# A change to a kernel

A Trainium2 kernel in raw Bass. Each change is traced through the code before it is run; then its result is given, and at the end why.

## The inputs

From the reference program:

~~~python
D_MODEL = 1024
BATCH = 1
SEQ = 1024
DEPTH = 1
N_MEM = 256
ML_HEADS = 4
ML_DIM = 1024
ML_HEAD_DIM = ML_DIM // ML_HEADS
ML_CHUNK = 128
HG_EXPAND = 128
HG_DIM = 1024
HG_HEADS = HG_DIM // HG_EXPAND
HG_VDIM = HG_DIM // HG_HEADS
HG_CHUNK = 64
X_HEADS = 4
X_HEAD_DIM = D_MODEL // X_HEADS
D_FF = 2816
CONV_W = 3
EPS = 1e-6
IN_SPLITS = (2 * ML_DIM, ML_DIM, ML_DIM, 4 * ML_HEADS,
             HG_DIM, HG_DIM, HG_DIM, HG_DIM, HG_DIM,
             D_MODEL, D_MODEL)
IN_DIM = 4 * ML_DIM + 4 * ML_HEADS + 5 * HG_DIM + 2 * D_MODEL
kernel_name = "hybrid_mlstm_hgrn2_gated_merge_encoder"
_drawn_inputs = setup_inputs
def setup_inputs(seed: int = 0) -> dict:
    key = jax.random.key(seed)
    ks = jax.random.split(key, 26)
    f32 = jnp.float32
    def nrm(k, shape, scale):
        return jax.random.normal(k, shape, f32) * scale
    def gain(k, shape):
        return 1.0 + 0.02 * jax.random.normal(k, shape, f32)
    fbias_mask = jnp.array([0.0, 1.0, 0.0, 1.0], f32)[:, None]
    ml_gate_b = (fbias_mask * jnp.linspace(3.0, 6.0, ML_HEADS, dtype=f32)[None, :])[None] \
        + nrm(ks[6], (DEPTH, 4, ML_HEADS), 0.1)
    return {
        "x": nrm(ks[0], (BATCH, SEQ, D_MODEL), 1.0),
        "mem": nrm(ks[1], (BATCH, N_MEM, D_MODEL), 1.0),
        "norm_mix_g": gain(ks[2], (DEPTH, D_MODEL)),
        "w_in": nrm(ks[3], (DEPTH, D_MODEL, IN_DIM), D_MODEL ** -0.5),
        "ml_conv_w": nrm(ks[4], (DEPTH, CONV_W, 2 * ML_DIM), CONV_W ** -0.5),
        "ml_conv_b": nrm(ks[5], (DEPTH, 2 * ML_DIM), 0.02),
        "ml_gate_b": ml_gate_b,
        "ml_norm_g": gain(ks[7], (DEPTH, ML_DIM)),
        "hg_lb": nrm(ks[8], (2, DEPTH + 1, HG_DIM), 0.1),
        "hg_norm_g": gain(ks[9], (DEPTH, HG_DIM)),
        "w_branch_m": nrm(ks[10], (DEPTH, ML_DIM, D_MODEL), ML_DIM ** -0.5),
        "w_branch_h": nrm(ks[11], (DEPTH, HG_DIM, D_MODEL), HG_DIM ** -0.5),
        "w_out": nrm(ks[12], (DEPTH, D_MODEL, D_MODEL), D_MODEL ** -0.5),
        "norm_x_g": gain(ks[13], (DEPTH, D_MODEL)),
        "norm_mem_g": gain(ks[14], (DEPTH, D_MODEL)),
        "w_q_x": nrm(ks[15], (DEPTH, D_MODEL, D_MODEL), D_MODEL ** -0.5),
        "w_kv_x": nrm(ks[16], (DEPTH, D_MODEL, 2 * D_MODEL), D_MODEL ** -0.5),
        "w_o_x": nrm(ks[17], (DEPTH, D_MODEL, D_MODEL), D_MODEL ** -0.5),
        "norm_ffn_g": gain(ks[18], (DEPTH, D_MODEL)),
        "w_up": nrm(ks[19], (DEPTH, D_MODEL, 2 * D_FF), D_MODEL ** -0.5),
        "ffn_conv_w": nrm(ks[20], (DEPTH, CONV_W, D_FF), CONV_W ** -0.5),
        "ffn_conv_b": nrm(ks[21], (DEPTH, D_FF), 0.02),
        "w_down": nrm(ks[22], (DEPTH, D_FF, D_MODEL), D_FF ** -0.5),
        "norm_final_g": gain(ks[23], (D_MODEL,)),
    }
def setup_inputs(seed=0):
    import zlib
    import numpy as np
    out = dict(_drawn_inputs(seed))
    spreads = {}
    factors = {'norm_mix_g': 3.933,
     'ml_conv_b': 64.0,
     'ml_norm_g': 21.671,
     'hg_lb': 8.0,
     'hg_norm_g': 8.0,
     'norm_x_g': 8.0,
     'norm_mem_g': 8.0,
     'norm_ffn_g': 14.424,
     'ffn_conv_b': 19.316,
     'norm_final_g': 8.441}
    for name, (base, spread) in spreads.items():
        noise = np.random.default_rng([zlib.crc32(name.encode()), seed]).standard_normal(out[name].shape)
        drawn = base * np.exp(spread * noise) if base else spread * noise
        out[name] = __import__('jax').numpy.asarray(drawn.astype(out[name].dtype))
    for name, factor in factors.items():
        out[name] = (out[name] * factor).astype(out[name].dtype)
    return out
~~~

## The kernel

This version passes the check below. Parts that the changes do not touch are left out, as marked.

~~~python
from contextlib import ExitStack
import concourse.bass as bass
from concourse import mybir
ALU = mybir.AluOpType
ACT = mybir.ActivationFunctionType
F32 = mybir.dt.float32
F32R = mybir.dt.float32r
U8 = mybir.dt.uint8
AX_X = mybir.AxisListType.X
P = 128
D = 1024
T = 1024
M = 256
KT = D // P
NT = T // P
HALF = T // 2
BC = 256
FF = 2816
EPS = 1e-6
ML_HEADS, HG_HEADS, X_HEADS = 4, 8, 4
XN = 6
LEVELS = 7
ROWS = 36
BWD = 32
GATE_COL = 4096
HG_T_COL, HG_N_COL, MERGE_COL = 4112, 7184, 9232
class Blk:
    def __init__(self, base, i=0, step=0):
        self.base, self.i, self.step = base, i, step
        self.slot = base % 2
    def ahead(self, k):
        return Blk(self.base + k, self.i, self.step)
    def count(self, k=0):
        return self.i * self.step + (self.base + 1 + k) if self.step else self.base + 1 + k
    def slot_dmas(self):
        c = 16 * (self.base // 2 + 1)
        return self.i * (8 * self.step) + c if self.step else c
    def unit(self, u, k=0):
        c = FIRST_UNITS + 4 * (self.base - k - KV - 1) + u + 1
        return self.i * (4 * self.step) + c if self.step else c
# ... lines 41 to 44 left out
B_ML = B_HGN + 8
B_GATE = B_ML + 16
B_BRANCH = B_GATE + 8
# ... lines 48 to 53 left out
class Group:
# ... lines 55 to 66 left out
    def unit(self, half, u, offset=0):
        return self.times(8, FIRST_UNITS + 4 * (B_FF - KV - 1 + half) + 8 * offset + u + 1)
class Line:
    def __init__(self, eng, sem):
        self.eng, self.sem, self.n = eng, sem, 0
# ... lines 72 to 75 left out
    def free(self, ins):
        self.n += 1
        ins.then_inc(self.sem, 1)
# ... lines 79 to 81 left out
def signal(eng, ins, sem, value):
    ins.then_inc(sem, 1)
    eng.wait_ge(sem, value)
def view(t, off, *dims):
    a = t[:]
    return bass.AP(a.tensor, off, [list(a.ap[0])] + [list(d) for d in dims])
def at(i, n):
    return slice(i, i + n) if isinstance(i, int) else bass.ds(i, n)
def half_view(t, h, n=T):
    return view(t, h * n // 2, [n + n // 2 - h * n, 2], [1, n // 2])
def half_chunks(t, h):
    return view(t, h * HALF, [T + HALF - h * T, 2], [P, NT // 2], [1, P])
def level_tot(l):
    return sum(2 * (T >> k) for k in range(1, l))
def build(nc, A, out):
# ... lines 97 to 100 left out
    with ExitStack() as ctx:
        def sb(name, shape, dt=F32, c=ctx):
            return c.enter_context(nc.sbuf_tensor(name, shape, dt))
        def sem(name):
            return ctx.enter_context(nc.semaphore(name))
# ... lines 106 to 108 left out
        rowsD = dram("decay_rows", [2, ROWS, T])
        hT = dram("hg_T", [3072, T])
        hN = dram("hg_N", [T, 2048])
        mT = dram("ml_T", [2048, T])
        mN = dram("ml_N", [T, 2048])
        mgT = dram("merge_gates_T", [2048, T])
        yT_d = dram("branch_T", [2048, T])
# ... lines 116 to 121 left out
        ident = sb("ident", [P, P])
        lmask = sb("lmask", [P, LEVELS, P], U8)
        cmask = sb("cmask", [P, 2, P])
# ... lines 125 to 137 left out
        cols = sb("cols", [P, 3, NT, 2, ML_HEADS])
        decb = sb("decb", [P, NT, 2, ML_HEADS])
        hcol = sb("hcol", [P, 2, NT, 2])
        icol = sb("icol", [P, 2, NT])
        hdec = sb("hdec", [P, NT, 2])
# ... lines 143 to 154 left out
        a_hi = sb("a_hi", [P, KT, T], F32R)
        with ExitStack() as c:
            a_raw = sb("a_raw", [P, KT, T], F32, c)
        a_lo = sb("a_lo", [P, KT, T], F32R)
# ... lines 159 to 174 left out
            lmask_f = sb("lmask_f", [P, LEVELS, P], F32, c)
        with ExitStack() as c:
# ... lines 177 to 206 stand in the diff
                b_raw = sb("b_raw", [P, KT, T], F32, c1)
            b_lo = sb("b_lo", [P, KT, T], F32R, c)
# ... lines 209 to 227 left out
        ps = ctx.enter_context(nc.psum_tensor("ps", [P, 8, 512], F32))
        psw = ps[:, :, :].rearrange("p b n -> p (b n)")
        const_ld, param_ld, g2_ld, ones_done, col_tr, col_ready, col_done, w_ld0 = [
            sem(n) for n in ("const_ld", "param_ld", "g2_ld", "ones_done", "col_tr", "col_ready", "col_done", "w_ld0")]
        w_ld1, w_hi, w_lo, unit_done, ev_done, st0, st1, kv_st0 = [
# ... lines 233 to 237 left out
        dve_line, pool_line, h_qld, h_vld, h_sig, h_init, h_lv, h_upd = [
            sem(n) for n in ("dve_line", "pool_line", "h_qld", "h_vld", "h_sig", "h_init", "h_lv", "h_upd")]
        h_updy, h_yc, h_pred, h_diag, h_kdt, h_kd, h_u, h_s = [
            sem(n) for n in ("h_updy", "h_yc", "h_pred", "h_diag", "h_kdt", "h_kd", "h_u", "h_s")]
        h_o, h_ss, h_sq, h_rs, h_gate, h_silu, h_y, h_yt = [
            sem(n) for n in ("h_o", "h_ss", "h_sq", "h_rs", "h_gate", "h_silu", "h_y", "h_yt")]
        h_ytc, h_st, conv_rd, conv_sig, conv_st, m_kt, m_kn, m_sel = [
            sem(n) for n in ("h_ytc", "h_st", "conv_rd", "conv_sig", "conv_st", "m_kt", "m_kn", "m_sel")]
        m_sc, m_arg, m_exp, m_p, m_kw, m_qw, m_in, m_hm = [
            sem(n) for n in ("m_sc", "m_arg", "m_exp", "m_p", "m_kw", "m_qw", "m_in", "m_hm")]
        m_uf, m_ub, m_c, m_ss, m_rs, m_q_ld, m_k_ld, m_one = [
            sem(n) for n in ("m_uf", "m_ub", "m_c", "m_ss", "m_rs", "m_q_ld", "m_k_ld", "m_one")]
        m_e_ld = [sem("m_e_ld%d" % k) for k in range(2)]
        m_w_ld = [sem("m_w_ld%d" % k) for k in range(2)]
        m_og, m_y, m_yt, m_ytc, m_st, op_hi, op_lo, gt_ld0 = [
            sem(n) for n in ("m_og", "m_y", "m_yt", "m_ytc", "m_st", "op_hi", "op_lo", "gt_ld0")]
        gt_ld1, gt_sig, br_done, br_st0, br_st1, kx_ld, a_sc, a_mx = [
            sem(n) for n in ("gt_ld1", "gt_sig", "br_done", "br_st0", "br_st1", "kx_ld", "a_sc", "a_mx")]
        a_exp, a_nrm, a_tr, a_pt, a_att, a_ev, a_st, acc_ld = [
            sem(n) for n in ("a_exp", "a_nrm", "a_tr", "a_pt", "a_att", "a_ev", "a_st", "acc_ld")]
        f_conv, f_gelu, f_mul, f_hi, f_lo, f_dn, f_acc, fin_sq = [
# ... lines 259 to 266 stand in the diff
        res_add = sem("res_add")
        w_ld, st, kv_st, nld = (w_ld0, w_ld1), (st0, st1), (kv_st0, kv_st1), (nld0, nld1)
# ... lines 269 to 272 left out
        def _(sp):
            for t, name in ((ident, "c_ident"), (lmask_f, "c_lmask"), (cmask, "c_cmask"),
                            (sel8, "c_sel8"), (greset, "c_reset")):
                sp.dma_start(t[:], A[name]).then_inc(const_ld, 16)
            def weights(b, src):
                if b.step or b.base >= 2:
                    sp.wait_ge(w_lo, b.count(-2))
# ... lines 280 to 286 left out
            for w, (name, t) in enumerate(NORM0):
# ... lines 288 to 294 left out
                src = mem if name == "mem" else x
                sp.dma_start(nb["xt"][:, w % 2], src[t * P:(t + 1) * P, :]).then_inc(nld[w % 2], 16)
# ... lines 297 to 301 left out
            with sp.Fori(0, 8) as i:
                for j, col in ((0, 0), (1, 2048)):
                    c = sp.snap(i * BC + col)
                    weights(Blk(B_ML + j, i, 2), w_in[:, :, at(c, BC)])
            stream(B_GATE, 8, MERGE_COL)
            wbh, wbm = wk("w_branch_h"), wk("w_branch_m")
# ... lines 308 to 313 stand in the diff
            wup = wk("w_up")
            raw_dn = raw[:, :, :].rearrange("p s (k n) -> p s k n", k=2)
# ... lines 316 to 318 left out
            def down_weights(g, before):
                b, r = g.down(before), g.times(BC, -before * BC)
                sp.wait_ge(w_lo, b.count(-2))
                rows_ = A["w_down"][0][at(r if isinstance(r, int) else sp.snap(r), BC), :]
                sp.dma_start(raw_dn[:, b.slot], rows_.rearrange("(k p) n -> p k n", p=P)).then_inc(w_ld[b.slot], 16)
# ... lines 324 to 336 left out
        def _(pool):
# ... lines 338 to 373 left out
            pool.dma_start(rowsD[0], gbc[:]).then_inc(rows_st, 16)
            pool.wait_ge(grow_act, 2)
            pool.dma_start(rowsD[1], gw[:, 0]).then_inc(rows_st, 16)
            pool.wait_ge(st[0], 16 * 13)
            pool.wait_ge(st[1], 16 * 12)
# ... lines 379 to 381 left out
            def load_q(h):
                for k in range(3):
                    r = h * P + k * D if isinstance(h, int) else pool.snap(h * P + k * D)
                    pool.dma_start(qfb[:, k], hT[at(r, P), :]).then_inc(h_qld, 16)
            def load_v(h):
# ... lines 387 to 404 stand in the diff
                signal(pool, pool.tensor_tensor(rstd[:, 1], rstd[:, 1], negh[:].to_broadcast([P, 8]), ALU.pow), h_rs, h + 1)
# ... lines 406 to 411 stand in the diff
            load_v(0)
            hg_pool(0, False)
# ... lines 414 to 445 stand in the diff
                pool.wait_ge(m_sel, j + 1)
                for s in range(NT):
                    jump = NT - 1 - 2 * s
                    if s:
                        if s == 1:
                            pool.wait_ge(m_q_ld, j * 16 + 16)
                        if s in (1, NT // 2):
                            pool.wait_ge(m_w_ld[s // 4], j * 32 + 32)
                        if s >= 3:
                            pool.wait_ge(m_in, j * NT + s - 1)
                        pool.tensor_tensor(view(qw, s % 2 * 4 * P, [2 * P, 2], [P, 2], [1, P]),
                                           view(mq, s * P, [jump * P, 2], [T, 2], [1, P]),
                                           view(wrow, s * P, [T + jump * P, 2], [0, 2], [1, P]), ALU.mult).then_inc(m_qw, 1)
                    if s < NT - 1:
                        if s >= 2:
                            pool.wait_ge(m_ub, j * (NT - 1) + s - 1)
                        pool.tensor_tensor(kw[:, s % 2], view(kN, s * BC, [jump * BC, 2], [1, BC]),
                                           view(hcol, 2 * NT + 2 * s, [2 * jump + 1, 2], [0, BC]), ALU.mult).then_inc(m_kw, 1)
                    if s == 0:
                        if not first:
                            pool.wait_ge(m_st, j * 16)
# ... lines 467 to 473 stand in the diff
                        pool.wait_ge(m_qw, j * (NT - 1) + NT // 2 - 1)
# ... lines 475 to 481 stand in the diff
                    load_mv(j + 1)
                pool.wait_ge(m_ss, j + 1)
                line(pool.tensor_tensor(rstd[:, 1], ss[:, 1], per_ml[:].to_broadcast([P, 8]), ALU.mult))
                line(pool.tensor_tensor(rstd[:, 1], rstd[:, 1], eps_col[:].to_broadcast([P, 8]), ALU.add))
# ... lines 486 to 490 left out
            def operand_loads(dst, src, tiles, loaded):
                for k in tiles:
                    pool.dma_start(dst[:, k], src[k * P:(k + 1) * P, :]).then_inc(loaded[k], 16)
            def gate_loads(q):
# ... lines 495 to 505 stand in the diff
                if q >= 2:
                    pool.wait_ge(br_done, q - 1)
# ... lines 508 to 510 left out
            pool.wait_ge(unit_done, Blk(B_BRANCH + 6).unit(3))
            operand_loads(a_raw, mergedT, range(KT - 2), a_ld)
            pool.wait_ge(unit_done, Blk(B_BRANCH + 7).unit(3))
# ... lines 514 to 517 left out
            pool.dma_start(na["gb"][:], A["norm_x_g"].to_broadcast([P, D])).then_inc(g2_ld, 16)
# ... lines 519 to 537 left out
        def _(act):
# ... lines 539 to 551 left out
            def norm_sq(w, bufs):
                if w < 10:
                    act.wait_ge(nld[w % 2], 16 * (w // 2 + 1))
                    src = bufs["xt"][:, w % 2]
                else:
                    t = (w - 10) % NT
                    act.wait_ge(res_add, 16 * ((w - 10) // NT) + 12 + t // 2 + 1)
                    src = acc[:, t]
# ... lines 560 to 568 left out
            def kv_out(n):
# ... lines 570 to 573 left out
                dst = kxT_d[n * BC:(n + 1) * BC, :] if n < 4 else vx_d[:, (n - 4) * BC:(n - 3) * BC]
# ... lines 575 to 644 left out
            def next_gates(h):
                act.wait_ge(h_qld, h * 48 + 48)
# ... lines 647 to 652 stand in the diff
                col = act.snap(h * BC) if step else 0
                row = act.snap(h * P + D) if step else D
                split_hi(bN)
                def level_keys(l):
                    if l == 0:
                        act.wait_ge(h_keys, h + 1)
                        if step:
                            act.wait_ge(h_st, h * 16)
# ... lines 661 to 703 left out
                act.wait_ge(h_o, h + 1)
# ... lines 705 to 707 left out
                act.wait_ge(h_yt, h + 1)
                if not last:
                    next_queries(h + 1)
                signal(act, act.activation(Yc[:], psw[:, 3072:4096], ACT.Copy, scale=gcol[:, 0:1]), h_ytc, h + 1)
# ... lines 712 to 717 stand in the diff
                raw_block(Blk(B_HGN + j), put_n(hN, j * BC), (16 * (13 + j), 16 * (12 + j)))
            hg_act(0, 0)
# ... lines 720 to 732 stand in the diff
                rowg = [[act.snap(j * (2 * BC) + k * BC + c * P) if step else k * BC + c * P for c in range(2)] for k in range(2)]
                rowy = act.snap(j * BC) if step else 0
                def gate_unit(k):
                    blk, u = b[k // 4], k % 4
                    c = u // 2
                    if u % 2 == 0:
                        act.wait_ge(st[c], j * 32 + 16 * (29 - c + k // 4))
                    act.wait_ge(unit_done, blk.unit(u))
                    signal(act, act.activation(ev[:, u], ps[:, u % 2], ACT.Copy), ev_done, blk.unit(u))
                    if u % 2:
                        act.dma_start(mgT[at(rowg[k // 4][c], P), :].rearrange("p (u n) -> p u n", u=2),
                                      ev[:, 2 * c:2 * c + 2]).then_inc(st[c], 16)
                def squares(s):
                    act.wait_ge(m_hm, j * NT + s + 1)
# ... lines 747 to 754 left out
                for s in range(NT - 1):
                    if s == 1:
                        split_hi(b[1])
                    if s == 5:
# ... lines 759 to 802 stand in the diff
                if n == 0:
                    for k in range(KT):
                        operand_hi(KT + k, b_hi, b_raw)
# ... lines 806 to 808 left out
                for c in range(2):
                    act.wait_ge(gt_ld[q % 2], 16 * (q // 2 + 1))
                    signal(act, act.activation(gt[:, q % 2], gt[:, q % 2], ACT.Sigmoid), gt_sig, q + 1)
                    if n == 0:
                        act.wait_ge(st[c], 16 * (37 - c))
# ... lines 814 to 834 left out
            for j in range(X_HEADS):
# ... lines 836 to 838 left out
                for t in range(NT + 1):
                    r = 8 * j + t
                    if t < NT:
# ... lines 842 to 844 left out
                        signal(act, act.activation(pr[:, r % 2], ps[:, 4 + r % 2, 0:M], ACT.Exp, bias=mx[:, r % 2, 1:2],
                                                   scale=BC ** -0.5, accum_out=mx[:, r % 2, 2:3]), a_exp, r + 1)
# ... lines 847 to 920 left out
        def _(dve):
# ... lines 922 to 925 left out
            def norm_mul(w, bufs):
# ... lines 927 to 931 left out
                src = bufs["xt"][:, w % 2] if w < 10 else acc[:, (w - 10) % NT]
                slot, first = (w % 2, 0) if w < 10 else ((w - 10) % NT % XN, 10 + (w - 10) // NT * NT)
# ... lines 934 to 1004 left out
            def hg_start(h):
# ... lines 1006 to 1012 left out
                for l in range(LEVELS):
# ... lines 1014 to 1016 left out
                        line(ins)
                    else:
# ... lines 1019 to 1024 stand in the diff
                dve.wait_ge(h_sig, h + 1)
                signal(dve, dve.tensor_tensor(qs[:], qs[:], qfb[:, 0], ALU.mult), h_q, h + 1)
                signal(dve, dve.tensor_tensor(X[:], fkd[:], qs[:].rearrange("p (o t) -> p o t", o=1).to_broadcast([P, 2, T]), ALU.mult),
# ... lines 1028 to 1072 left out
                dve.wait_ge(h_u, h * 2 + 1)
                line(dve.tensor_copy(Sall[:, 0, 1], U(0, 0)))
                dve.wait_ge(h_u, h * 2 + 2)
                line(dve.tensor_copy(Sall[:, 1, NT - 2], U(1, NT - 1)))
                for k in range(1, NT - 1):
# ... lines 1078 to 1080 left out
                    if k < NT - 2:
                        line(ins)
                    else:
# ... lines 1084 to 1089 stand in the diff
                dve.wait_ge(h_rs, h + 1)
                for c in range(NT):
                    ins = dve.scalar_tensor_tensor(qs[:, c * P:(c + 1) * P], psw[:, 2048 + c * P:2048 + (c + 1) * P], rstd[:, 1, c:c + 1],
# ... lines 1093 to 1102 left out
                split_lo(Blk(B_HGN + j + 1))
            hg_dve(0, 0)
# ... lines 1105 to 1121 stand in the diff
                dve.wait_ge(m_exp, j * 2 + h + 1)
                signal(dve, dve.scalar_tensor_tensor(half_view(Em, h), view(ps, 2048 + h * 512, [512 - h * 1024, 2], [1, 512]), BC ** -0.5,
                                                     half_view(Em, h), ALU.mult, ALU.mult), m_p, j * 2 + h + 1)
            def ml_dve(j, step, last=False):
                line.restart()
# ... lines 1127 to 1132 stand in the diff
                    step_c = 2 * (cb - cf) + 1
                    dve.wait_ge(m_in, g + 1)
                    raw_den = view(ps, 2 * 512 + BC, [512, 2])
# ... lines 1136 to 1159 left out
                    if s == 1:
                        split_lo(b[1])
                        if step:
                            dve.wait_ge(m_ytc, j)
                        f2 = dve.snap(j * 2) if step else 0
                        line(dve.tensor_copy(gcol[:], ml_g[:, at(f2, 2)]))
                    if s == NT // 2 and not last:
                        input_cols(j + 1)
                        decay_args(j + 1, 0)
                    if s == 5:
                        split_lo(b[1].ahead(1))
# ... lines 1171 to 1176 stand in the diff
                    ins = dve.scalar_tensor_tensor(Hm[:, c], Hm[:, c], rstd[:, 1, c:c + 1], mo[:, c], ALU.mult, ALU.mult)
                    if c < NT - 1:
# ... lines 1179 to 1198 stand in the diff
                if n == 0:
                    for k in range(KT):
                        operand_lo(KT + k, b_hi, b_lo, b_raw)
# ... lines 1202 to 1204 left out
                for c in range(2):
                    dve.wait_ge(gt_sig, q + 1)
                    dve.wait_ge(ev_done, Blk(B_BRANCH + n).unit(2 * c + 1))
# ... lines 1208 to 1306 left out
        def _(pe):
# ... lines 1308 to 1312 left out
            W = (whi, wlo)
# ... lines 1314 to 1326 left out
            def first_T(b, op, o0):
                pe.wait_ge(w_lo, b.count())
                for k in range(KT):
                    pe.wait_ge(op_lo, o0 + k + 1)
                    for u in range(4):
                        if k == 0:
                            wait_bank(b, u)
                        c, t = u // 2, u % 2
                        for q, (sw, mw) in enumerate(((0, 0), (0, 1), (1, 0))):
                            ins = pe.matmul(ps[:, u], W[sw][:, b.slot, k, c * P:(c + 1) * P], op[mw][:, k, t * HALF:(t + 1) * HALF],
                                            start=k == 0 and q == 0, stop=k == KT - 1 and q == 2)
                        if k == KT - 1:
                            ins.then_inc(unit_done, 1)
# ... lines 1340 to 1357 left out
            opA, opB = (a_hi, a_lo), (b_hi, b_lo)
            def norm_tr(w, bufs):
# ... lines 1360 to 1363 left out
                slot = w % 2 if w < 10 else (w - 10) % NT % XN
# ... lines 1365 to 1402 left out
            for k in range(4):
                if k == 3:
                    pe.wait_ge(grow_dve, 3)
                    for q in range(3):
                        for c in range(NT):
                            i = q * NT + c
                            o = (4 + i // 12) * 512 + (i % 12) * ROWS
                            src = gw[:, 1 + q] if q < 2 else gi
# ... lines 1411 to 1419 left out
            def hg_pe(h, step):
# ... lines 1421 to 1424 left out
                def dense(n=1):
                    for _ in range(n):
                        f, b, u, p = next(fill)
                        f(b, u, p, opA)
# ... lines 1429 to 1485 left out
            def ml_scores(j):
                pe.wait_ge(m_q_ld, j * 16 + 16)
                pe.wait_ge(m_kn, j + 1)
                for c in range(NT):
                    o = 2048 + c * P
                    for k in range(2):
                        ins = pe.matmul(psw[:, o:o + P], mk[:, k, c * P:(c + 1) * P], mq[:, k, c * P:(c + 1) * P], start=k == 0, stop=k == 1)
                ins.then_inc(m_sc, 1)
            def ml_keys(j):
                pe.wait_ge(m_k_ld, j * 16 + 16)
                for c in range(NT):
                    for k in range(2):
# ... lines 1498 to 1503 stand in the diff
                def dense():
                    b_, u, part = next(fill)
                    c, t = u // 2, u % 2
                    if part == 0:
                        pe.wait_ge(ev_done, b_.unit(u - 2))
                        if u == 0:
                            pe.wait_ge(w_lo, b_.count())
                    for k in range(4 * part, 4 * part + 4):
                        for q, (sw, mw) in enumerate(((0, 0), (0, 1), (1, 0))):
                            ins = pe.matmul(ps[:, u % 2], W[sw][:, b_.slot, k, c * P:(c + 1) * P], opA[mw][:, k, t * HALF:(t + 1) * HALF],
# ... lines 1514 to 1519 stand in the diff
                    if s:
                        pe.wait_ge(m_qw, u7)
                        pe.wait_ge(m_c, u7)
                        pe.wait_ge(m_hm, g)
# ... lines 1524 to 1526 left out
                    elif step:
                        pe.wait_ge(m_ytc, j)
                    if s in (0, NT // 2):
                        pe.wait_ge(m_p, j * 2 + s // 4 + 1)
# ... lines 1531 to 1537 stand in the diff
                        if s == 0:
                            pe.wait_ge(m_p, j * 2 + 2)
# ... lines 1540 to 1543 left out
                        dense()
                if not last:
# ... lines 1546 to 1574 stand in the diff
            for n in range(4):
                for u in range(4):
# ... lines 1577 to 1581 left out
            for j in range(X_HEADS):
# ... lines 1583 to 1589 left out
                def dense():
                    for f in fill:
                        half_T(*f, opA)
                        break
# ... lines 1594 to 1704 left out
~~~

## The check

Each version is built for the chip and then run in the instruction-level simulator with its race detector on. The run must end, and the outputs must be finite and agree with the reference within bounds. A version can fail by a data race, a semaphore race, a deadlock, NaN or inf, wrong values, a read of memory that it has not written, or a refusal by the build. The simulator fills memory that was never written with NaN and refuses most reads of bytes that still belong to an earlier tile.

## Change 1, to the kernel above

~~~diff
--- before.py
+++ after.py
@@ -177,30 +177,34 @@
             qfb = sb("qfb", [P, 3, T], F32, c)
             vg = sb("vg", [P, 2, NT, P], F32, c)
             fkd = sb("fkd", [P, 2, T], F32, c)
+            Y = sb("Y", [P, 2, T], F32, c)
             tot = sb("tot", [P, 2 * (T - NT)], F32, c)
             X = sb("X", [P, 2, T], F32, c)
-            Y = sb("Y", [P, 2, T], F32, c)
+            qs = sb("qs", [P, T], F32, c)
             Yc = sb("Yc", [P, T], F32, c)
-            qs = sb("qs", [P, T], F32, c)
             Am = sb("Am", [P, NT, P], F32, c)
             Sall = sb("Sall", [P, 2, NT, P], F32, c)
             cv = sb("cv", [P, T], F32, c)
             cs = sb("cs", [P, T], F32, c)
             gv = cs[:].rearrange("p (c v) -> p c v", c=NT)
         with ExitStack() as c:
+            Em = sb("Em", [P, 2, T], F32, c)
+            mv = sb("mv", [P, NT, BC + 1], F32, c)
+            kw = sb("kw", [P, 2, 2, BC], F32, c)
             mq = sb("mq", [P, 2, T], F32, c)
-            mk = sb("mk", [P, 2, T], F32, c)
-            Em = sb("Em", [P, 2, T], F32, c)
+            with ExitStack() as c1:
+                mk = sb("mk", [P, 2, T], F32, c1)
+            y_lo = sb("y_lo", [P, 2, T], F32R, c)
+            with ExitStack() as c1:
+                kN = sb("kN", [P, NT, BC], F32, c1)
+            y_hi = sb("y_hi", [P, 2, T], F32R, c)
             wrow = sb("wrow", [P, 2, T], F32, c)
-            mv = sb("mv", [P, NT, BC + 1], F32, c)
-            kN = sb("kN", [P, NT, BC], F32, c)
-            mo = sb("mo", [P, NT, BC], F32, c)
-            Hm = sb("Hm", [P, NT, BC], F32, c)
-            kw = sb("kw", [P, 2, 2, BC], F32, c)
             qw = sb("qw", [P, 2, 2, 2, P], F32, c)
             C = sb("C", [P, 2, 2, BC + 1], F32, c)
             sq = sb("sq", [P, 2, BC], F32, c)
             den = sb("den", [P, 2, 2], F32, c)
+            Hm = sb("Hm", [P, NT, BC], F32, c)
+            mo = sb("mo", [P, NT, BC], F32, c)
         with ExitStack() as c:
             b_hi = sb("b_hi", [P, KT, T], F32R, c)
             with ExitStack() as c1:
@@ -259,8 +263,9 @@
             sem(n) for n in ("f_conv", "f_gelu", "f_mul", "f_hi", "f_lo", "f_dn", "f_acc", "fin_sq")]
         fin_rs, fin_mul, fin_st, h_sgate, h_q, h_keys, h_ksum = [
             sem(n) for n in ("fin_rs", "fin_mul", "fin_st", "h_sgate", "h_q", "h_keys", "h_ksum")]
-        m_v_ld, m_o_ld = [
-            sem(n) for n in ("m_v_ld", "m_o_ld")]
+        m_v_ld, m_o_ld, y_ld, y_cut, y_sub, y_rd = [
+            sem(n) for n in ("m_v_ld", "m_o_ld", "y_ld", "y_cut", "y_sub", "y_rd")]
+        ya_ld = [sem("ya_ld%d" % k) for k in range(4)]
         a_ld = [sem("a_ld%d" % k) for k in range(KT)]
         b_ld = [sem("b_ld%d" % k) for k in range(KT)]
         x_ld = [sem("x_ld%d" % k) for k in range(4)]
@@ -308,6 +313,12 @@
             for j in range(4):
                 weights(Blk(B_BRANCH + 2 * j), wbh[:, :, j * BC:(j + 1) * BC])
                 weights(Blk(B_BRANCH + 2 * j + 1), wbm[:, :, j * BC:(j + 1) * BC])
+                if j == 0:
+                    sp.wait_ge(h_st, 128)
+                    sp.wait_ge(unit_done, Blk(B_GATE + 7).unit(3))
+                    for n, (k, w) in enumerate(((2, 1), (3, 1), (4, 2), (6, 2), (0, 2))):
+                        src = yT_d[D + k * P:D + (k + w) * P, :].rearrange("(k p) t -> p k t", p=P)
+                        sp.dma_start(a_raw[:, k:k + w], src).then_inc(ya_ld[min(n, 3)], 16)
             for b0, name in ((B_OUT, "w_out"), (B_Q, "w_q_x"), (B_O, "w_o_x")):
                 for j in range(4):
                     weights(Blk(b0 + j), wk(name)[:, :, j * BC:(j + 1) * BC])
@@ -387,18 +398,42 @@
                 for k in range(2):
                     c = h * P + k * D if isinstance(h, int) else pool.snap(h * P + k * D)
                     pool.dma_start(vg[:, k], hN[:, at(c, P)].rearrange("(c p) n -> p c n", p=P)).then_inc(h_vld, 16)
+            def ml_cols(j, k):
+                return at(j * BC + k * D if isinstance(j, int) else pool.snap(j * BC + k * D), BC)
+            def load_mq(j):
+                pool.dma_start(mq[:], mT[ml_cols(j, 0), :].rearrange("(k p) t -> p k t", p=P)).then_inc(m_q_ld, 16)
+            def load_mk(j):
+                pool.dma_start(mk[:], mT[ml_cols(j, 1), :].rearrange("(k p) t -> p k t", p=P)).then_inc(m_k_ld, 16)
+            def load_mv(j):
+                pool.dma_start(mv[:, :, 0:BC], mN[:, ml_cols(j, 0)].rearrange("(c p) n -> p c n", p=P)).then_inc(m_v_ld, 16)
+            def load_rows(dst, kind, j, h, loaded):
+                for d in range(2):
+                    r = BWD * d + j if isinstance(j, int) else pool.snap(j + BWD * d)
+                    o = HALF * (d ^ h)
+                    pool.dma_start(dst[:, d, o:o + HALF], rowsD[kind, at(r, 1), o:o + HALF].to_broadcast([P, HALF])).then_inc(loaded, 16)
             def hg_pool(h, last):
                 line.restart()
                 if not last:
                     pool.wait_ge(h_init, h + 1)
                     load_q(h + 1)
+                else:
+                    pool.wait_ge(h_init, HG_HEADS)
+                    for k in range(2):
+                        load_rows(Em, 0, 0, k, m_e_ld[k])
                 for c in range(2):
                     pool.wait_ge(conv_sig, h * 2 + c + 1)
                     line(pool.tensor_tensor(cv[:], cv[:], cs[:], ALU.mult))
                     r = h * BC + c * P if isinstance(h, int) else pool.snap(h * BC + c * P)
                     pool.dma_start(mT[at(r, P), :], cv[:]).then_inc(conv_st, 16)
+                if last:
+                    pool.wait_ge(conv_st, 160)
+                    pool.wait_ge(h_kdt, 2 * HG_HEADS)
+                    load_mk(0)
                 pool.wait_ge(h_gate, h + 1)
                 signal(pool, pool.tensor_tensor(gv, gv, vg[:, 1], ALU.mult), h_silu, h + 1)
+                if last:
+                    pool.wait_ge(h_u, 2 * HG_HEADS)
+                    load_mq(0)
                 pool.wait_ge(h_ss, h + 1)
                 line(pool.tensor_tensor(rstd[:, 1], ss[:, 1], per_hg[:].to_broadcast([P, 8]), ALU.mult))
                 line(pool.tensor_tensor(rstd[:, 1], rstd[:, 1], eps_col[:].to_broadcast([P, 8]), ALU.add))
@@ -406,6 +441,15 @@
                 if not last:
                     pool.wait_ge(h_o, h + 1)
                     load_v(h + 1)
+                else:
+                    pool.wait_ge(h_o, HG_HEADS)
+                    signal(pool, pool.memset(mv[:, :, BC:BC + 1], 1.0), m_one, 1)
+                    pool.wait_ge(st[0], 16 * 28)
+                    pool.wait_ge(st[1], 16 * 27)
+                    load_mv(0)
+                    pool.wait_ge(h_yt, HG_HEADS)
+                    for k in range(2):
+                        load_rows(wrow, 1, 0, k, m_w_ld[k])
             load_q(0)
             pool.wait_ge(st[0], 16 * 21)
             pool.wait_ge(st[1], 16 * 20)
@@ -414,32 +458,11 @@
             with pool.Fori(1, HG_HEADS - 1) as h:
                 hg_pool(h, False)
             hg_pool(HG_HEADS - 1, True)
-            def ml_cols(j, k):
-                return at(j * BC + k * D if isinstance(j, int) else pool.snap(j * BC + k * D), BC)
-            def load_q(j):
-                pool.dma_start(mq[:], mT[ml_cols(j, 0), :].rearrange("(k p) t -> p k t", p=P)).then_inc(m_q_ld, 16)
-            def load_k(j):
-                pool.dma_start(mk[:], mT[ml_cols(j, 1), :].rearrange("(k p) t -> p k t", p=P)).then_inc(m_k_ld, 16)
-            def load_mv(j):
-                pool.dma_start(mv[:, :, 0:BC], mN[:, ml_cols(j, 0)].rearrange("(c p) n -> p c n", p=P)).then_inc(m_v_ld, 16)
-            def load_rows(dst, kind, j, h, loaded):
-                for d in range(2):
-                    r = BWD * d + j if isinstance(j, int) else pool.snap(j + BWD * d)
-                    o = HALF * (d ^ h)
-                    pool.dma_start(dst[:, d, o:o + HALF], rowsD[kind, at(r, 1), o:o + HALF].to_broadcast([P, HALF])).then_inc(loaded, 16)
             pool.wait_ge(conv_st, 256)
             pool.wait_ge(h_y, HG_HEADS)
-            load_k(0)
-            load_q(0)
             pool.wait_ge(h_st, 128)
-            for h in range(2):
-                load_rows(Em, 0, 0, h, m_e_ld[h])
-            for h in range(2):
-                load_rows(wrow, 1, 0, h, m_w_ld[h])
-            signal(pool, pool.memset(mv[:, :, BC:BC + 1], 1.0), m_one, 1)
             pool.wait_ge(st[0], 16 * 29)
             pool.wait_ge(st[1], 16 * 28)
-            load_mv(0)
             def ml_pool(j, first, last=False):
                 line.restart()
                 pool.wait_ge(m_kn, j + 1)
@@ -467,7 +490,11 @@
                         pool.dma_start(mo[:], mN[:, ml_cols(j, 1)].rearrange("(c p) n -> p c n", p=P)).then_inc(m_o_ld, 16)
                         if not last:
                             pool.wait_ge(m_sc, j + 1)
-                            load_k(j + 1)
+                            load_mk(j + 1)
+                        else:
+                            pool.wait_ge(m_sc, ML_HEADS)
+                            pool.wait_ge(h_st, 128)
+                            pool.dma_start(mk[:], yT_d[D:D + BC, :].rearrange("(k p) t -> p k t", p=P)).then_inc(y_ld, 16)
                     if s == NT // 2 and not last:
                         pool.wait_ge(m_in, j * NT + NT // 2)
                         load_rows(Em, 0, j + 1, 0, m_e_ld[0])
@@ -475,7 +502,7 @@
                         load_rows(wrow, 1, j + 1, 0, m_w_ld[0])
                 if not last:
                     pool.wait_ge(m_qw, j * (NT - 1) + NT - 1)
-                    load_q(j + 1)
+                    load_mq(j + 1)
                     load_rows(wrow, 1, j + 1, 1, m_w_ld[1])
                     pool.wait_ge(m_in, j * NT + NT)
                     load_rows(Em, 0, j + 1, 1, m_e_ld[1])
@@ -495,11 +522,11 @@
                 j, kind, c = q // 4, 1 - q // 2 % 2, q % 2
                 r = kind * D + j * BC + c * P
                 pool.dma_start(gt[:, q % 2], mgT[r:r + P, :]).then_inc(gt_ld[q % 2], 16)
-            pool.wait_ge(unit_done, Blk(B_GATE + 7).unit(3))
-            pool.wait_ge(h_st, 128)
-            operand_loads(a_raw, yT_d[D:2 * D, :], range(KT), a_ld)
+            pool.wait_ge(y_rd, 1)
+            pool.wait_ge(m_st, 48)
+            operand_loads(b_raw, yT_d[0:D, :], range(KT - 2), b_ld)
             pool.wait_ge(m_st, 64)
-            operand_loads(b_raw, yT_d[0:D, :], range(KT), b_ld)
+            operand_loads(b_raw, yT_d[0:D, :], range(KT - 2, KT), b_ld)
             pool.wait_ge(st[0], 16 * 37)
             pool.wait_ge(st[1], 16 * 36)
             for q in range(16):
@@ -647,6 +674,22 @@
                 signal(act, act.activation(qfb[:, 1:3], qfb[:, 1:3], ACT.Sigmoid), h_sgate, h + 1)
             def next_queries(h):
                 signal(act, act.activation(qs[:], qfb[:, 0], ACT.Sigmoid), h_sig, h + 1)
+            def token_keys(j):
+                act.wait_ge(m_kt, j + 1)
+                signal(act, act.activation(kN[:].rearrange("p c k -> p (c k)"), psw[:, 2048:4096], ACT.Copy,
+                                           scale=BC ** -0.5), m_kn, j + 1)
+            def decay_exp(j, h):
+                act.wait_ge(m_arg, j * 2 + h + 1)
+                signal(act, act.activation(half_view(Em, h), half_view(Em, h), ACT.Exp), m_exp, j * 2 + h + 1)
+            def operand_hi(o, hi, loaded, k=None):
+                k = o % KT if k is None else k
+                if o // KT == 1:
+                    act.wait_ge(b_ld[k], 16)
+                elif o // KT == 0:
+                    act.wait_ge(*((ya_ld[min(o, 2)], 16) if o < 4 else (ya_ld[3], 32)))
+                else:
+                    act.wait_ge(a_ld[k], 16 * (o // KT - 1))
+                signal(act, act.activation(hi[:, k], loaded[:, k], ACT.Copy), op_hi, o + 1)
             def hg_act(h, step, last=False):
                 line.restart()
                 bT, bN = Blk(B_ML, h, step), Blk(B_ML + 1, h, step)
@@ -712,6 +755,9 @@
                 act.dma_start(yT_d[at(row, P), :], Yc[:]).then_inc(h_st, 16)
                 unit_out(bN, 3)
                 put(1)
+                if last:
+                    for k in range(2):
+                        decay_exp(0, k)
             next_gates(0)
             next_queries(0)
             for j in (6, 7):
@@ -720,13 +766,6 @@
             with act.Fori(1, HG_HEADS - 1) as h:
                 hg_act(h, 2)
             hg_act(HG_HEADS - 1, 2, True)
-            def token_keys(j):
-                act.wait_ge(m_kt, j + 1)
-                signal(act, act.activation(kN[:].rearrange("p c k -> p (c k)"), psw[:, 2048:4096], ACT.Copy,
-                                           scale=BC ** -0.5), m_kn, j + 1)
-            def decay_exp(j, h):
-                act.wait_ge(m_arg, j * 2 + h + 1)
-                signal(act, act.activation(half_view(Em, h), half_view(Em, h), ACT.Exp), m_exp, j * 2 + h + 1)
             def ml_act(j, step, last=False):
                 line.restart()
                 b = [Blk(B_GATE, j, step), Blk(B_GATE + 1, j, step)]
@@ -759,44 +798,46 @@
                         split_hi(b[1].ahead(1))
                     if s > NT // 2:
                         squares(s - 1)
-                    gate_unit(s)
+                    if s < 6:
+                        gate_unit(s)
                     if s == 3:
                         act.wait_ge(m_o_ld, j * 16 + 16)
                         signal(act, act.activation(mo[:], mo[:], ACT.Sigmoid), m_og, j + 1)
                     if s == NT // 2 and not last:
                         decay_exp(j + 1, 0)
+                if last:
+                    act.wait_ge(y_ld, 16)
+                    act.wait_ge(m_kw, ML_HEADS * (NT - 1))
+                    signal(act, act.activation(y_hi[:], mk[:], ACT.Copy), y_cut, 1)
                 squares(NT - 2)
                 squares(NT - 1)
+                gate_unit(6)
                 if not last:
                     token_keys(j + 1)
                     decay_exp(j + 1, 1)
+                else:
+                    gate_unit(7)
+                    for p in range(2):
+                        operand_hi(p, a_hi, a_raw, p + 2)
                 act.wait_ge(m_yt, j + 1)
                 staged = mo[:].rearrange("p c n -> p (c n)").rearrange("p (k t) -> p k t", k=2)
                 for k in range(2):
-                    o = (2 + 4 * k) * 512
+                    o = (4 + 2 * k if last else 2 + 4 * k) * 512
                     ins = act.activation(staged[:, k], psw[:, o:o + D], ACT.Copy, scale=gcol[:, k:k + 1])
                     if k:
                         signal(act, ins, m_ytc, j + 1)
                     else:
                         line.free(ins)
                 act.dma_start(yT_d[at(rowy, BC), :].rearrange("(k p) t -> p k t", p=P), staged).then_inc(m_st, 16)
-                gate_unit(7)
+                if not last:
+                    gate_unit(7)
             token_keys(0)
-            for h in range(2):
-                decay_exp(0, h)
             ml_act(0, 0)
             with act.Fori(1, ML_HEADS - 1) as j:
                 ml_act(j, 2)
             ml_act(ML_HEADS - 1, 2, True)
-            def operand_hi(o, hi, loaded):
-                k = o % KT
-                if o // KT == 1:
-                    act.wait_ge(b_ld[k], 16)
-                else:
-                    act.wait_ge(a_ld[k], 16 * max(o // KT, 1))
-                signal(act, act.activation(hi[:, k], loaded[:, k], ACT.Copy), op_hi, o + 1)
-            for k in range(KT):
-                operand_hi(k, a_hi, a_raw)
+            for p in range(2, KT):
+                operand_hi(p, a_hi, a_raw, (p + 2) % KT)
             q = 0
             for n in range(8):
                 split_hi(Blk(B_BRANCH + n + 1))
@@ -1019,6 +1060,17 @@
                         signal(dve, ins, h_keys, h + 1)
             def key_sums(h):
                 signal(dve, dve.tensor_tensor(Sall[:, 0].rearrange("p c v -> p (c v)"), Y[:, 0], Y[:, 1], ALU.add), h_ksum, h + 1)
+            def head_cols(j):
+                line.free(dve.tensor_copy(hcol[:], cols[:, 0:2, :, :, at(j, 1)].rearrange("p q c d o -> p q c (d o)")))
+                signal(dve, dve.tensor_copy(hdec[:], decb[:, :, :, at(j, 1)].rearrange("p c d o -> p c (d o)")), m_sel, j + 1)
+            def input_cols(j):
+                line(dve.tensor_copy(icol[:].rearrange("p d c -> p c d"), cols[:, 2, :, :, at(j, 1)].rearrange("p c d o -> p c (d o)")))
+            def decay_args(j, h):
+                dve.wait_ge(m_e_ld[h], j * 32 + 32)
+                line(dve.tensor_tensor(half_chunks(Em, h), half_chunks(Em, h),
+                                       view(icol, h * NT // 2, [NT + NT // 2 - h * NT, 2], [1, NT // 2], [0, P]), ALU.add))
+                signal(dve, dve.tensor_tensor(half_chunks(Em, h), half_chunks(Em, h),
+                                              view(cmask, 0, [P, 2], [0, NT // 2], [1, P]), ALU.min), m_arg, j * 2 + h + 1)
             def hg_dve(h, step, last=False):
                 line.restart()
                 bT, bN = Blk(B_ML, h, step), Blk(B_ML + 1, h, step)
@@ -1084,6 +1136,11 @@
                         signal(dve, ins, h_s, h + 1)
                 if not last:
                     hg_start(h + 1)
+                else:
+                    head_cols(0)
+                    input_cols(0)
+                    for k in range(2):
+                        decay_args(0, k)
                 dve.wait_ge(h_sq, h + 1)
                 signal(dve, dve.tensor_reduce(ss[:, 1], Sall[:, 0], AX_X, ALU.add), h_ss, h + 1)
                 dve.wait_ge(h_silu, h + 1)
@@ -1105,17 +1162,6 @@
             with dve.Fori(1, HG_HEADS - 1) as h:
                 hg_dve(h, 2)
             hg_dve(HG_HEADS - 1, 2, True)
-            def head_cols(j):
-                line.free(dve.tensor_copy(hcol[:], cols[:, 0:2, :, :, at(j, 1)].rearrange("p q c d o -> p q c (d o)")))
-                signal(dve, dve.tensor_copy(hdec[:], decb[:, :, :, at(j, 1)].rearrange("p c d o -> p c (d o)")), m_sel, j + 1)
-            def input_cols(j):
-                line(dve.tensor_copy(icol[:].rearrange("p d c -> p c d"), cols[:, 2, :, :, at(j, 1)].rearrange("p c d o -> p c (d o)")))
-            def decay_args(j, h):
-                dve.wait_ge(m_e_ld[h], j * 32 + 32)
-                line(dve.tensor_tensor(half_chunks(Em, h), half_chunks(Em, h),
-                                       view(icol, h * NT // 2, [NT + NT // 2 - h * NT, 2], [1, NT // 2], [0, P]), ALU.add))
-                signal(dve, dve.tensor_tensor(half_chunks(Em, h), half_chunks(Em, h),
-                                              view(cmask, 0, [P, 2], [0, NT // 2], [1, P]), ALU.min), m_arg, j * 2 + h + 1)
             def decayed_scores(j, h):
                 if h == 0:
                     dve.wait_ge(m_sc, j + 1)
@@ -1127,6 +1173,8 @@
                 b = [Blk(B_GATE, j, step), Blk(B_GATE + 1, j, step)]
                 for h in range(2):
                     decayed_scores(j, h)
+                if not step:
+                    dve.wait_ge(h_st, 128)
                 for s in range(NT):
                     g = j * NT + s
                     cf, cb = s, NT - 1 - s
@@ -1171,6 +1219,9 @@
                 if not last:
                     head_cols(j + 1)
                     decay_args(j + 1, 1)
+                else:
+                    dve.wait_ge(y_cut, 1)
+                    signal(dve, dve.tensor_tensor(y_lo[:], mk[:], y_hi[:], ALU.subtract), y_sub, 1)
                 dve.wait_ge(m_og, j + 1)
                 dve.wait_ge(m_rs, j + 1)
                 for c in range(NT):
@@ -1179,20 +1230,16 @@
                         line.free(ins)
                     else:
                         signal(dve, ins, m_y, j + 1)
-            head_cols(0)
-            input_cols(0)
-            for h in range(2):
-                decay_args(0, h)
             ml_dve(0, 0)
             with dve.Fori(1, ML_HEADS - 1) as j:
                 ml_dve(j, 2)
             ml_dve(ML_HEADS - 1, 2, True)
-            def operand_lo(o, hi, lo, loaded):
-                k = o % KT
+            def operand_lo(o, hi, lo, loaded, k=None):
+                k = o % KT if k is None else k
                 dve.wait_ge(op_hi, o + 1)
                 signal(dve, dve.tensor_tensor(lo[:, k], loaded[:, k], hi[:, k], ALU.subtract), op_lo, o + 1)
-            for k in range(KT):
-                operand_lo(k, a_hi, a_lo, a_raw)
+            for p in range(KT):
+                operand_lo(p, a_hi, a_lo, a_raw, (p + 2) % KT)
             q = 0
             for n in range(8):
                 split_lo(Blk(B_BRANCH + n + 1))
@@ -1498,6 +1545,13 @@
                         o = 2048 + c * BC + k * P
                         ins = pe.transpose(psw[:, o:o + P], mk[:, k, c * P:(c + 1) * P], ident[:])
                 ins.then_inc(m_kt, 1)
+            def result_T(j, banks):
+                pe.wait_ge(m_y, j + 1)
+                for k in range(2):
+                    for c in range(NT):
+                        o = banks[k] * 512 + c * P
+                        ins = pe.transpose(psw[:, o:o + P], Hm[:, c, k * P:(k + 1) * P], ident[:])
+                ins.then_inc(m_yt, 1)
             def ml_pe(j, step, last=False):
                 b = [Blk(B_GATE, j, step), Blk(B_GATE + 1, j, step)]
                 fill = iter([(b[k], u, p) for k in range(2) for u in range(4) for p in range(2)])
@@ -1514,6 +1568,13 @@
                                             start=k == 0 and q == 0, stop=k == KT - 1 and q == 2)
                     if part:
                         ins.then_inc(unit_done, 1)
+                if not step:
+                    ml_keys(0)
+                    dense()
+                    ml_scores(0)
+                    dense()
+                    pe.wait_ge(ev_done, b[0].unit(-1))
+                    pe.wait_ge(m_one, 1)
                 pe.wait_ge(m_v_ld, j * 16 + 16)
                 for s in range(NT):
                     g, u7 = j * NT + s, j * (NT - 1) + s
@@ -1531,7 +1592,7 @@
                     for d, c in ((0, s), (1, NT - 1 - s)):
                         ins = pe.matmul(ps[:, 2 + d, 0:BC + 1], Em[:, d, c * P:(c + 1) * P], mv[:, c], start=s == 0, stop=True)
                     ins.then_inc(m_in, 1)
-                    if s >= (3 if last else 1):
+                    if s >= (1 if step else 3):
                         dense()
                     if s < NT - 1:
                         pe.wait_ge(m_kw, u7 + 1)
@@ -1546,29 +1607,38 @@
                     ml_keys(j + 1)
                     dense()
                     ml_scores(j + 1)
-                else:
-                    for _ in range(3):
-                        dense()
-                pe.wait_ge(m_y, j + 1)
-                for k in range(2):
-                    for c in range(NT):
-                        o = (2 + 4 * k) * 512 + c * P
-                        ins = pe.transpose(psw[:, o:o + P], Hm[:, c, k * P:(k + 1) * P], ident[:])
-                ins.then_inc(m_yt, 1)
+                    result_T(j, (2, 6))
                 dense()
+                if last:
+                    dense()
             pe.wait_ge(h_ytc, HG_HEADS)
             pe.wait_ge(h_y, HG_HEADS)
-            ml_keys(0)
-            ml_scores(0)
-            pe.wait_ge(ev_done, Blk(B_GATE).unit(-1))
-            pe.wait_ge(m_one, 1)
             ml_pe(0, 0)
             with pe.Fori(1, ML_HEADS - 1) as j:
                 ml_pe(j, 2)
             ml_pe(ML_HEADS - 1, 2, True)
-            pe.wait_ge(ev_done, Blk(B_BRANCH).unit(-1))
-            pe.wait_ge(m_ytc, ML_HEADS)
-            first_T(Blk(B_BRANCH), opA, 0)
+            def branch_first(b):
+                pe.wait_ge(w_lo, b.count())
+                pe.wait_ge(y_sub, 1)
+                pe.wait_ge(m_hm, ML_HEADS * NT)
+                for k in range(KT):
+                    op = (y_hi, y_lo) if k < 2 else opA
+                    if k == 2:
+                        result_T(ML_HEADS - 1, (4, 6))
+                    if k >= 2:
+                        pe.wait_ge(op_lo, k - 1)
+                    for u in (2, 3, 0, 1) if k == 0 else range(4):
+                        if k == u == 0:
+                            pe.wait_ge(ev_done, b.unit(-1))
+                        c, t = u // 2, u % 2
+                        for q, (sw, mw) in enumerate(((0, 0), (0, 1), (1, 0))):
+                            ins = pe.matmul(ps[:, u], W[sw][:, b.slot, k, c * P:(c + 1) * P], op[mw][:, k, t * HALF:(t + 1) * HALF],
+                                            start=k == 0 and q == 0, stop=k == KT - 1 and q == 2)
+                        if k == KT - 1:
+                            ins.then_inc(unit_done, 1)
+                    if k == 1:
+                        ins.then_inc(y_rd, 1)
+            branch_first(Blk(B_BRANCH))
             first_T(Blk(B_BRANCH + 1), opB, KT)
             for n in range(2, 8):
                 whole(half_T, Blk(B_BRANCH + n), opB if n % 2 else opA)
~~~

### Trace

1. Hunks in order.
- SBUF: `Y` and `qs` move. The ML buffers are reordered, `y_lo` takes the bytes of `mk`, and `y_hi` those of `kN`.
- New semaphores: `y_ld`, `y_cut`, `y_sub`, `y_rd`, `ya_ld[4]`.
- SP: loads `a_raw` in five pieces.
- Pool: head 0's `Em`, `mk`, `mq`, `mv` and `wrow` loads move into the last `hg_pool`. `mk` takes `yT_d[D:D+BC]` in the last head, and the `b_raw` loads split 6 + 2.
- ACT: `decay_exp(0, k)` is earlier, `gate_unit(6)` and `(7)` move, `y_hi` is new, and the last evacuation reads banks 4-7.
- DVE: `head_cols(0)` and `decay_args(0)` are earlier; `y_lo` and a wait on `h_st` are new.
- PE: `dense` redistribution, `result_T`, `branch_first`.

2. Byte maps, from the shared base.
- HG: `qfb` 0-12288, `vg` -20480, `fkd` -28672, `Y` -36864, `tot` -44992, `X` -53184, `qs` -57280, `Yc` -61376, `Am` -65472, `Sall` -73664, `cv` -77760, `cs` -81856.
- ML: `Em` 0-8192, `mv` -16416, `kw` -20512, `mq` -28704, `mk`/`y_lo` -36896, `kN`/`y_hi` -45088, `wrow` -53280, `qw` -57376, `C` -61488, `sq` -63552, `den`, `Hm` 63584-71776, `mo` -79968.
- ML stays below HG's end, so no growth arises here.

3. Does an early load hit live HG bytes?
- `Em` covers `qfb[0:2]`. The wait `h_init >= 8` is the one that lets other heads reload all of `qfb`.
- `mv` covers `qfb[2]`, `vg[:,0]` and 32 bytes of `vg[:,1]`. It waits for `h_o`, the condition for reloading `vg`; Pool's own read of `vg[:,1]` was awaited through `h_silu`.
- `wrow` covers `X` and the first 96 bytes of `qs`. `h_yt >= 8` follows the transposes of the finished result, after `h_o`.

4. `mk` covers `Y` and 32 bytes of `tot` after `h_kdt >= 16`; `mq` covers `fkd` and 32 bytes of `Y` after `h_u >= 16`. The bytes of `tot` are the first level's totals, since `level_tot(1)` is 0. The readers of `Y` around the key transposes, and the scalar of the state scan, stand in lines left out. The printed `key_sums` fills `Sall[:, 0]`, which the copies after `h_u` overwrite, so it belongs earlier in the head. Nothing printed reads `Y` or `fkd` later; this stays a residual risk.

5. Is the DRAM source ready? `mk` of head 0 is `mT` rows 1024-1279, written at h=4; that is store 10, and `conv_st >= 160` is 16*10. `mq` rows 0-255 come earlier. `mv` reads `mN` columns 0-255, written at h=0. The waits 28 and 27 are one store per semaphore below the final 29 and 28, so head 7's own `put(1)` is not needed and Pool cannot stall on it. The wait for `rowsD`'s stores is not in a printed line; the new position is still after those hidden lines.

6. ML writes while HG is ending.
- `qw` touches 96 bytes of `Yc`, and `C` most of it, while the store of `Yc` may be in flight. Pool keeps `pool.wait_ge(h_st, 128)` before `ml_pool`, and DVE gains `dve.wait_ge(h_st, 128)` before its loop. Both close.
- `kN` over `tot` follows PE's `h_ytc` and `h_y` waits through `m_kt`.
- `mo` over `cv` and `cs` follows Pool's `conv_st` 256 and `h_y` 8.

7. Order in the last HG head. DVE runs `decay_args` between `h_s` and `h_sq`, and needs only `m_e_ld`, which Pool issues at the top of `hg_pool`. Pool then stops at `h_kdt` and `h_u` before `h_rs`; DVE needs `h_silu` and `h_rs` only after `h_sq`, later than `h_u`. ACT's `decay_exp` comes last and needs `m_arg`. No cycle appears.

8. Dense count, 16 items per head.
- j=0: 2 before the loop, 7 at s=0..6, 5 at s=3..7, 2 after: 16.
- j=1,2: 7+7+2 = 16. j=3: 7+7, then two: 16.
- The first two of j=0 use bank 0 after `ev_done` of unit -2; `unit(-1)` is awaited before banks 2-3 are used.
- ACT's `gate_unit(s)` needs 2(s+1) items. For j=0 the counts after s=1,3,5 are 4,7,11, and gate 5's item 12 falls at s=6.
- `gate_unit(6)` needs item 14, at s=7, and sits after `squares(7)`. PE's item 15 asks only for unit 5's eviction.

9. `y_hi` and `y_lo`. The load into `mk` waits `m_sc >= 4`, so head 3's scores and key transposes have been read. ACT writes `y_hi` over `kN` after `m_kw >= 28`, 4*7, Pool's last read. DVE subtracts in place, element on element, after `y_cut`; PE waits `y_sub`. `y_ld` needs only Pool's s=0 step and `h_st`. Both buffers have F32R writers, as the other operand halves do.

10. `ya_ld`. o=0 takes k=2 (`ya_ld[0]`), o=1 takes k=3, o=2,3 take 4,5 (`ya_ld[2]`), and o=4..7 take 6,7,0,1 and wait 32 on `ya_ld[3]`, both loads complete. A full count is what the Trainium skill's DMA page requires. SP waits for the last gate unit, so `a_raw`, which is `a_lo`'s bytes, and `a_hi` are free. `a_ld` loses its first load, and `16 * (o // KT - 1)` gives 16 for group 2, matching.

11. `branch_first`. k=0,1 read `y_hi` and `y_lo`, rows D to D+255, with the `w_branch_h` block. k=2..7 wait `op_lo` 1..6, the order of p+2. At k=0, banks 2,3 come first, guarded by `m_hm >= 32`, DVE's last read there; banks 0,1 wait for `ev_done` of the last gate unit. The PSUM page's rule that banks must be kept apart holds, with `result_T` in 4-7 after `m_y`, and ACT reading `(4+2k)*512`. The accumulation groups in banks 0-3 stay open undisturbed, because a `first_mm` clears only its own bank.

12. Could `result_T` inside the block hang? It needs `m_y`; DVE needs `y_cut`, `m_og`, `m_rs`. ACT makes `y_cut` and the squares, then gate 7 from items already issued, then `op_hi` 1,2 from SP's loads, and only then waits `m_yt`. PE's wait for `op_lo` 1 follows `result_T`; DVE reaches it after `m_y`. SP's branch weights need `w_lo` of the last two gate blocks, made by s=1. No cycle.

13. `b_raw` starts at 32768. Tiles 0-5 end at 57344, over `y_lo`'s tail, `y_hi`, `wrow` and `qw`, below `C` at 57376. `y_rd` follows PE's last read of these, and Pool's `wrow` reads precede it through `m_qw`. Rows 0-767 are heads 0-2, `m_st >= 48`. Tiles 6,7 cover `C`, `sq`, `den` and part of `Hm`; they wait 64, which follows `m_yt`. `b_hi` follows `b_ld`.

14. Weighing: no printed line yields a fault. The riskiest new access is the early `mk`/`mq` load over `Y` and `fkd`, held by `h_kdt` and `h_u`, whose neighbours are partly unseen; next is `b_raw` over the y halves, closed by `pool.wait_ge(y_rd, 1)`. The forecast is a pass, with a data race as the leading alternative.

Verdict before the run: it passes the check (chance of passing: 79 in 100).

### Result

The version passed the check. It also gave the right result on a Trainium2 chip.

## Why change 1 passed

A near version failed with a data race:

~~~text
RaceCondition: Single-core race (core 0)
WRITE(Hm) without proper synchronization with prior op READ(Yc) that updates h_st to 128, but this WRITE only waited on h_st >= 112. The prior op is SDMA packets on HWDGE queue of Activation (qActDynamicHW) engines 0,1,2,3,4,5,6,7,8,9,10,11,12,13,14,15 (#71 on engine 0).
Prior Instruction I-1935 : ACT DMACopy wait:S[h_ytc]>=8 out=[dt.float32@branch_T_set+1966080:[[1024, 128], [1, 1024]]] in=[dt.float32@Yc_set:[[1024, 128], [1, 1024]]] queue=qActDynamicHW mode=Copy oob_is_err=True cce_op=AluOpType.bypass single_packet=False ant_dge_precooked=True  update:S[h_st]+=16
[cut]
~~~

From that version to this one (the hunks that bear on the fault; 4 others are left out):

~~~diff
--- before.py
+++ after.py
@@ -181,6 +181,6 @@
             tot = sb("tot", [P, 2 * (T - NT)], F32, c)
             X = sb("X", [P, 2, T], F32, c)
+            qs = sb("qs", [P, T], F32, c)
             Yc = sb("Yc", [P, T], F32, c)
-            qs = sb("qs", [P, T], F32, c)
             Am = sb("Am", [P, NT, P], F32, c)
             Sall = sb("Sall", [P, 2, NT, P], F32, c)
@@ -199,6 +199,4 @@
                 kN = sb("kN", [P, NT, BC], F32, c1)
             y_hi = sb("y_hi", [P, 2, T], F32R, c)
-            mo = sb("mo", [P, NT, BC], F32, c)
-            Hm = sb("Hm", [P, NT, BC], F32, c)
             wrow = sb("wrow", [P, 2, T], F32, c)
             qw = sb("qw", [P, 2, 2, 2, P], F32, c)
@@ -206,4 +204,6 @@
             sq = sb("sq", [P, 2, BC], F32, c)
             den = sb("den", [P, 2, 2], F32, c)
+            Hm = sb("Hm", [P, NT, BC], F32, c)
+            mo = sb("mo", [P, NT, BC], F32, c)
         with ExitStack() as c:
             b_hi = sb("b_hi", [P, KT, T], F32R, c)
@@ -459,4 +461,5 @@
             pool.wait_ge(conv_st, 256)
             pool.wait_ge(h_y, HG_HEADS)
+            pool.wait_ge(h_st, 128)
             pool.wait_ge(st[0], 16 * 29)
             pool.wait_ge(st[1], 16 * 28)
@@ -1169,4 +1174,6 @@
                 for h in range(2):
                     decayed_scores(j, h)
+                if not step:
+                    dve.wait_ge(h_st, 128)
                 for s in range(NT):
                     g = j * NT + s
~~~

The place that could most easily break is the end of the last HGRN head. ACT's store of `Yc` into `yT_d` may still be reading SBUF when the first mLSTM head writes over those bytes.

By declared sizes from the shared base, `Yc` lies at 57280-61376. `qw` ends at 57376 and covers its first 96 bytes; `C`, at 57376-61488, covers the rest. `pool.wait_ge(h_st, 128)` stands before `ml_pool`, whose products fill `qw`. `if not step: dve.wait_ge(h_st, 128)` stands before DVE's loop.

In the near version `Yc` stood before `qs`, at 53184-57280, and `mo` and `Hm` came straight after `y_hi`, which puts `Hm` at 53280-61472. Both waits were missing. The message names that pair: WRITE(`Hm`) against I-1935's READ(`Yc`), with only `h_st >= 112` behind it, which is 7*16, likely from ACT's `act.wait_ge(h_st, h * 16)`.

The fix moves `Hm` to 63584-71776, off `Yc`, and adds both waits. In the kernel before the change, Pool's `h_st` wait stood before the `Em` and `wrow` loads that the head needs.

The deciding rule comes from the message and the DMA skill page: only the full semaphore count shows that a DMA has finished.

The trace in hindsight. Step 6 decided it: recounted, `qw` takes 96 bytes of `Yc` and `C` the other 4000, and both `h_st` 128 waits are quoted. The near version's race is a fault of this kind. Step 14 ranked the `mk`/`mq` loads and `y_rd` as riskier and left the `Yc` store out, though step 6 had closed it.

Other recounts hold: 16 `dense` items per head, `conv_st` 160 as store 10, the `ya_ld` order, and `b_raw` tiles 0-5 ending at 57344.

Steps 4 and 5 rested on left-out lines (other readers of `Y` and `fkd`, the wait for `rowsD`). The pass settles both for the simulator's schedule. `Hm` over the tail of `Am` and part of `Sall` was not traced.

To carry over. When SBUF buffers are re-laid so that a later phase reuses earlier bytes, list which new buffer covers the source of each DMA store still in flight. For each engine that writes there, find a wait on that store's last full count, its own or one that reaches it through another engine's signal.
